# A change to a kernel

A Trainium2 kernel in raw Bass. Each change is traced through the code before it is run; then its result is given, and at the end why.

## The inputs

From the reference program:

~~~python
D_MODEL = 1024
BATCH = 1
SEQ = 1024
DEPTH = 1
MIX_WIDTH = D_MODEL
ATTN_WIDTH = MIX_WIDTH // 2
POOL_WIDTH = MIX_WIDTH - ATTN_WIDTH
HEAD_DIM = 64
N_HEADS = ATTN_WIDTH // HEAD_DIM
POOL_WINDOWS = (2, 4, 8, 16)
N_POOL_GROUPS = len(POOL_WINDOWS)
POOL_GROUP = POOL_WIDTH // N_POOL_GROUPS
D_FF = 4 * D_MODEL
PLE_DIM = 256
Q_BLOCK = 128
LN_EPS = 1e-5
RMS_EPS = 1e-6
DN_ALPHA = float((2 * DEPTH) ** 0.25)
DN_BETA = float((8 * DEPTH) ** -0.25)
PROJ_WIDTH = 3 * ATTN_WIDTH + POOL_WIDTH
_first_inputs = first_inputs
_narrow_inputs = first_inputs
CHUNK = 64
MIX_WIDTH_2 = D_MODEL
CONV_CH = MIX_WIDTH_2 // 2
CONV_WIDTH = 31
CONV_GROUPS = 8
HGRN_WIDTH = MIX_WIDTH_2 - CONV_CH
HGRN_HEADS = 4
HGRN_DK = HGRN_WIDTH // HGRN_HEADS
HGRN_DV = HGRN_WIDTH // HGRN_HEADS
IN_COLS = 2 * CONV_CH + 4 * HGRN_WIDTH
D_FF_2 = 4 * D_MODEL
GN_EPS = 1e-5
_first_inputs_2 = second_inputs
_narrow_inputs_2 = second_inputs
N_MEM = 256
EPS = 1e-6
MLSTM_HEADS = 4
QKV_BLOCK = 4
def setup_inputs(seed=0):
    out = dict(first_inputs(seed))
    for name, value in second_inputs(seed + 1).items():
        if name != "x":
            out[name + "_2"] = value
    for name, value in third_inputs(seed + 2).items():
        if name != "x":
            out[name + "_3"] = value
    return out
def setup_inputs(seed=0):
    import zlib
    import numpy as np
    out = dict(_drawn_inputs(seed))
    spreads = {}
    factors = {'g_norm_3': 2.792, 'conv_b_3': 10.27, 'g_head_3': 5.899, 'g_mem_3': 2.978}
    for name, (base, spread) in spreads.items():
        noise = np.random.default_rng([zlib.crc32(name.encode()), seed]).standard_normal(out[name].shape)
        drawn = base * np.exp(spread * noise) if base else spread * noise
        out[name] = __import__('jax').numpy.asarray(drawn.astype(out[name].dtype))
    for name, factor in factors.items():
        out[name] = (out[name] * factor).astype(out[name].dtype)
    return out
~~~

## The kernel

This version passes the check below. Parts that the changes do not touch are left out, as marked.

~~~python
import numpy as np
import concourse.bass as bass
import concourse.mybir as mybir
F32 = mybir.dt.float32
F32R = mybir.dt.float32r
ALU = mybir.AluOpType
ACT = mybir.ActivationFunctionType
AX = mybir.AxisListType
P = 128
S = 1024
D = 1024
NT = S // P
NK = D // P
HALF = 512
COLS = 512
NBANK = 4
# ... lines 17 to 20 left out
HEAD_DIM = 64
# ... lines 22 to 39 left out
        self.bank_free = sem("bank_free")
# ... lines 41 to 58 left out
    wt = m.wt
# ... lines 60 to 85 left out
def split_products(m, pe, out, lhs, rhs, first, last):
    pe.matmul(out, m.parts(lhs[0]), m.parts(rhs[0]), start=first, stop=False)
    pe.matmul(out, m.parts(lhs[0]), m.parts(rhs[1]), start=False, stop=False)
    return pe.matmul(out, m.parts(lhs[1]), m.parts(rhs[0]), start=False, stop=last)
# ... lines 90 to 100 left out
    wt = m.wt
# ... lines 102 to 129 left out
        self.var_ready, self.root_ready, self.rows_ready, self.turned, self.copied = (
            m.sem(f"{name}_{s}") for s in ("var_ready", "root_ready", "rows_ready", "turned", "copied"))
# ... lines 132 to 181 left out
def pool_steps(m, pool, u, g, w, buf_a, buf_b, diff_ready):
    src, bufs, d = u[:, g, :], [buf_a, buf_b], 1
    while d < w:
# ... lines 185 to 189 left out
        src, bufs, d = dst, bufs[::-1], 2 * d
# ... lines 191 to 200 left out
    wt, norm = m.wt, Norm(m, "ln1", LN_EPS)
    wt.plan([8, 8])
    base = wt.outs
# ... lines 204 to 265 left out
    wt = m.wt
# ... lines 267 to 271 left out
    n0, base = wt.used, wt.outs
# ... lines 273 to 479 left out
def per_layer_embedding(nc, m, a, following):
    wt = m.wt
# ... lines 482 to 484 left out
    base = wt.outs
    p_in, turned, copied, ple_done, ple_free, gate_ready, gated = (m.sem(f"ple_{x}") for x in (
# ... lines 487 to 495 left out
    with nc.Block() as block:
# ... lines 497 to 509 left out
        def _(pe):
            pe.wait_ge(p_in, 32)
            for k in range(2):
                for half in range(2):
                    n = 2 * k + half
                    if n >= 2:
                        pe.wait_ge(copied, n - 1)
# ... lines 517 to 520 left out
            pe.wait_ge(copied, 4)
# ... lines 522 to 578 left out
        def _(act):
            for n in range(4):
                act.wait_ge(turned, n + 1)
                act.activation(p_T[:, n // 2, (n % 2) * HALF:(n % 2 + 1) * HALF], m.bank[:, 6 + n % 2, :],
                               ACT.Copy).then_inc(copied, 1)
            def gate_out(q):
# ... lines 585 to 587 left out
                act.activation(gate[q % 2], m.bank[:, (base + q) % NBANK, :], ACT.Sigmoid).then_inc(gate_ready, 1)
# ... lines 589 to 593 left out
class Tail:
    LAG = 3
    def __init__(self, m, name, kind, gain, offset, gate=None, at=1):
        self.m, self.kind, self.gain, self.offset, self.gate = m, kind, gain, offset, gate
        self.stat_ready, self.root_ready, self.x_ready, self.x_root, self.rows_ready, self.turned, self.copied = (
            m.sem(f"{name}_{s}") for s in ("stat_ready", "root_ready", "x_ready", "x_root", "rows_ready", "turned", "copied"))
# ... lines 600 to 639 left out
    def turn(self, pe, i):
        m = self.m
        pe.wait_ge(self.rows_ready, i + 1)
        for g in range(2):
            if i >= 1:
                pe.wait_ge(self.copied, 2 * i + g - 1)
# ... lines 646 to 655 left out
    def mean_square(self, act, src, i, out, ready):
        m = self.m
        m.act_link(act, act.activation(self.junk[i % 2], src, ACT.Square, accum_out=out[:, 0:1]))
        act.activation(out[:, 1:2], out[:, 0:1], ACT.Sqrt, scale=1.0 / D, bias=m.eps_col(RMS_EPS)).then_inc(ready, 1)
# ... lines 660 to 668 left out
    def scalar_copy(self, act, i):
        m = self.m
        for k in range(NK):
            if k % 4 == 0:
                act.wait_ge(self.turned, 2 * i + k // 4 + 1)
            ins = act.activation(m.xT[:, k, i * P:(i + 1) * P], m.bank[:, 6 + k // 4, (k % 4) * P:(k % 4 + 1) * P],
                                 ACT.Identity, scale=self.gain[:, k:k + 1],
                                 bias=self.offset[:, k:k + 1] if self.offset is not None else 0.0)
            if k % 4 == 3:
                ins.then_inc(self.copied, 1)
# ... lines 679 to 692 left out
def project_2(nc, m, a, following):
    wt = m.wt
    wt.plan([8] * 6)
    base = wt.outs
# ... lines 697 to 702 left out
    with nc.Block() as block:
# ... lines 704 to 716 left out
        def _(act):
            for n in range(48):
                c, o = n // 8, n % 8
                act.wait_ge(wt.mm_done, base + n + 1)
                src = m.bank[:, (base + n) % NBANK, :]
                if c == 4:
                    act.activation(iv[:, o, :], src, ACT.Copy).then_inc(wt.bank_free, 1)
# ... lines 724 to 726 left out
                act.activation(dst, src, func, bias=m.c("b_in_2", 4 * c + o // 2)).then_inc(wt.bank_free, 1)
        @block.gpsimd
        def _(pool):
            for k in range(4):
                pool.wait_ge(wt.bank_free, NBANK + base + 8 + 2 * k + 2)
                pool.tensor_tensor(val[:, k, :], val[:, k, :], gate[:, k, :], ALU.mult).then_inc(gated, 1)
            pool.wait_ge(irow_in, 16)
            for i in range(NT):
                pool.wait_ge(wt.bank_free, NBANK + base + 32 + i + 1)
# ... lines 736 to 762 left out
def group_norm_and_hgrn(nc, m, a):
    wt = m.wt
    y, cv, hg = m.R[2][:, 4:8, :], m.R[2][:, 0:4, :], m.R[2][:, 4:8, :]
    q, sig, g = m.R[3][:, 0:4, :], m.R[3][:, 4:8, :], m.R[4][:, 4:8, :]
    W, X = m.R[1], m.X
# ... lines 768 to 803 left out
    with nc.Block() as block:
# ... lines 805 to 916 left out
        def _(act):
# ... lines 918 to 923 left out
            def root(n):
# ... lines 925 to 927 left out
                act.activation(r, r, ACT.Exp, scale=-0.5).then_inc(s.gn_root, 1)
            def powers(h, l):
# ... lines 930 to 938 left out
                act.activation(side(e, l, 0), side(e, l, 0), ACT.Exp, scale=-1.0).then_inc(s.e_early, 1)
                act.activation(side(e, l, 1), side(e, l, 1), ACT.Exp).then_inc(s.e_late, 1)
            def turned(h):
                for half in range(2):
                    act.wait_ge(s.ke_turned, 2 * h + half + 1)
                    act.activation(half_of(sig[:, h, :], half), m.bank[:, 6 + half, :], ACT.Copy).then_inc(s.ke_copied, 1)
# ... lines 945 to 949 left out
            def roots(h):
                for half in range(2):
# ... lines 952 to 954 left out
                    act.activation(r, r, ACT.Exp, scale=-0.5).then_inc(s.ors_ready, 1)
# ... lines 956 to 959 left out
            for n in range(4):
                act.wait_ge(row_done, n + 1)
                act.activation(half_of(m.gb[:, n // 2, :], n % 2), m.bank[:, n, :], ACT.Copy).then_inc(row_out, 1)
# ... lines 963 to 978 left out
            for n in range(8):
                c = half_of(cv[:, n // 2, :], n % 2)
                act.activation(c, c, ACT.Silu, scale=m.c("gn_gain", n // 2), bias=m.c("gn_bias", n // 2)).then_inc(s.gn_out, 1)
# ... lines 982 to 999 left out
        def _(dve):
# ... lines 1001 to 1006 left out
            for r, (at, name) in enumerate(((16, "g_post_mix"), (40, "g_post_ffn"))):
                col = m.mod[:, at:at + 8]
                m.dve_link(dve, dve.tensor_tensor(col, col, m.cols(name, 0, 8), ALU.mult))
                for k in range(8):
                    dve.tensor_scalar(diag[8 * r + k], m.ident, col[:, k:k + 1], None, ALU.mult).then_inc(diag_ready, 1)
# ... lines 1012 to 1125 left out
def mix_out_2(nc, m, a, following):
    wt = m.wt
# ... lines 1128 to 1130 left out
    base, split0 = wt.outs, m.splits
    with nc.Block() as block:
# ... lines 1133 to 1146 left out
        def _(dve):
# ... lines 1148 to 1153 left out
            for n in range(2):
                for i in range(NT):
                    G = base + 8 * n + i
                    dve.wait_ge(wt.mm_done, G + 1)
                    dve.tensor_copy(m.Y[:, i, n * COLS:(n + 1) * COLS], m.bank[:, G % NBANK, :]).then_inc(wt.bank_free, 1)
                    if n == 1:
                        dve.wait_ge(wt.bank_free, NBANK + G + 1)
# ... lines 1161 to 1164 left out
N_MEM = 256
# ... lines 1166 to 1170 left out
CHUNKS_3 = {"xm": (0, 1), "zm": (2, 3), "om": (4, 5), "qa": 6, "ka": 7, "va": 8, "za": 9, "qx": 10, "zx": 11}
def project_attention(nc, m, a, following):
    wt = m.wt
    wt.plan([8] * 4)
    base = wt.outs
    q, k, va, za = m.R[2][:, 0:4, :], m.R[2][:, 4:8, :], m.va, m.R[3][:, 4:8, :]
# ... lines 1177 to 1183 left out
    with nc.Block() as block:
# ... lines 1185 to 1197 left out
        def _(pe):
            def rope(first):
                def go(g):
# ... lines 1201 to 1203 left out
                    pe.wait_ge(wt.bank_free, NBANK + base + u + 1)
# ... lines 1205 to 1211 left out
        def _(act):
            for n in range(32):
                c, o = n // 8, n % 8
                act.wait_ge(wt.mm_done, base + n + 1)
                src = m.bank[:, (base + n) % NBANK, :]
                if c < 2:
                    act.activation(part(n), src, ACT.Copy, scale=A_DIM ** -0.5 if c == 0 else 1.0).then_inc(wt.bank_free, 1)
                elif c == 2:
                    act.activation(va[:, o, :], src, ACT.Copy).then_inc(wt.bank_free, 1)
                else:
                    act.activation(za[:, o // 2, (o % 2) * HALF:(o % 2 + 1) * HALF], src, ACT.Silu).then_inc(wt.bank_free, 1)
# ... lines 1223 to 1242 left out
            dve.wait_ge(wt.mm_done, base + 24)
            split_weights(dve, m, n0 + 4, spare)
            m.splits += 7
def dilated_attention(nc, m, a, chunks, following):
    wt = m.wt
    wt.plan([8] * 8)
    q, k, va, y = m.R[2][:, 0:4, :], m.R[2][:, 4:8, :], m.va, m.R[3][:, 4:8, :]
    T = m.R[4]
    logc = T[:, 0, :]
    SB, PT = [T[:, 1, :], T[:, 2, :]], [T[:, 3, :], T[:, 4, :]]
    stage = [T[:, 5, 0:HALF], T[:, 5, HALF:S]]
    o_rows = [m.cst[:, 3 + b, :] for b in range(2)]
# ... lines 1255 to 1260 stand in the diff
    MEM = 58
    F.feature = [f for _, f in chunks]
    spare = m.extra[:].rearrange("p (k n) -> p k n", n=COLS)
    rest = [T[:, 6 + b, h * HALF:(h + 1) * HALF] for b in range(2) for h in range(2)] + \
           [m.gb[:, b, h * HALF:(h + 1) * HALF] for b in range(2) for h in range(2)]
    F.high = [[spare[:, j, :] for j in range(NK)], rest]
    NG = 8 * len(chunks)
    units = [(2 * p + odd, t) for p in range(A_HEADS // 2) for t in range(NT) for odd in range(2)]
    N = len(units)
    tab, s_done, max_ready, exp_ready, turned, copied, o_done, rows_ready, o_turned, y_ready = (
        m.sem(f"da_{x}") for x in ("table_in", "scores", "max", "exp", "turned", "copied", "out_done", "out_rows",
                                   "out_turned", "out"))
    F.w_high_ready, F.w_split, staged, m.stage_out = (
        m.sem("da_w_high_ready"), m.sem("da_w_split"), m.sem("da_staged"), [m.sem(f"da_stage_out_{b}") for b in range(2)])
    halves = lambda t: 1 if t < 4 else 2
    turns = [sum(halves(t) for _, t in units[:n + 1]) for n in range(N)]
    st = m.da_stat
    with nc.Block() as block:
        @block.sync
        def _(sp):
            sp.dma_start(logc, a.log_count).then_inc(tab, 16)
            for c in range(wt.issued - wt.used, 2):
                wt.load(sp, m.wbuf, chunk(a.w_in_3, chunks[c][0]))
            for n in range(NG):
                sp.wait_ge(staged, n + 1)
                sp.dma_start(a.f_spill[n], stage[n % 2]).then_inc(m.stage_out[n % 2], 16)
                if n % 8 == 7 and n // 8 + 2 < len(chunks):
                    wt.load(sp, m.wbuf, chunk(a.w_in_3, chunks[n // 8 + 2][0]))
                if n == MEM:
                    for i in range(MEM_T):
                        sp.dma_start(mem[i], a.mem_3[i * P:(i + 1) * P, :]).then_inc(mem_in, 16)
            for ap in following:
                wt.load(sp, m.wbuf, ap)
        @block.tensor
# ... lines 1295 to 1308 stand in the diff
                for g in range(halves(t)):
# ... lines 1310 to 1316 stand in the diff
                h, t = units[n]
                pe.wait_ge(copied, turns[n])
# ... lines 1319 to 1334 stand in the diff
                if 1 <= n <= N:
                    turn(n - 1)
                if n >= 4 and n % 2 == 0:
                    turn_out(n // 2 - 2)
                if 2 <= n < N + 2:
                    out(n - 2)
            wt.used += len(chunks)
            wt.outs += NG
        @block.scalar
        def _(act):
            act.preload_act_table_set("exp_and_others")
            for n in range(N + 1):
                if n < N:
                    w = (units[n][1] + 1) * P
                    act.wait_ge(max_ready, n + 1)
                    act.activation(SB[n % 2][:, 0:w], SB[n % 2][:, 0:w], ACT.Exp, bias=st[:, n % 3, 1:2],
                                   accum_out=st[:, n % 3, 2:3]).then_inc(exp_ready, 1)
                if n < NG:
                    act.wait_ge(wt.mm_done, F.base + n + 1)
# ... lines 1354 to 1365 stand in the diff
                if n >= 1:
                    u = n - 1
                    t = units[u][1]
                    if u >= 2:
                        act.wait_ge(o_done, u - 1)
# ... lines 1371 to 1377 stand in the diff
                act.activation(x[:, 1:2], x[:, 0:1], ACT.Sqrt, bias=m.eps_col(RMS_EPS))
        @block.vector
        def _(dve):
            def logits(n):
                h, t = units[n]
                w = (t + 1) * P
                x = st[:, n % 3]
# ... lines 1385 to 1391 stand in the diff
            def split(c, j):
                low, high = m.wbuf[:, (F.n0 + c) % 2, j, :], F.high[c % 2][j]
                if j == 0:
                    dve.wait_ge(wt.loaded[(F.n0 + c) % 2], 16 * ((F.n0 + c) // 2 + 1))
                    dve.wait_ge(wt.mm_done, F.base + 8 * (c - 1))
                high_part(m, dve, high, low).then_inc(F.w_high_ready, 1)
                dve.wait_ge(F.w_high_ready, 8 * (c - 1) + j + 1)
                low_part(m, dve, high, low).then_inc(F.w_split, 1)
            def rows(n):
                x = st[:, n % 3]
                if n >= 4 and n % 2 == 0:
                    dve.wait_ge(o_turned, n // 2 - 1)
# ... lines 1404 to 1419 stand in the diff
            dve.wait_ge(tab, 16)
            for n in range(N + 3):
                if n >= 3:
                    rows(n - 3)
                if n < N:
                    logits(n)
                if SILU < n <= NG:
                    silu(n - 1)
                if n // 8 + 1 < len(chunks):
                    split(n // 8 + 1, n % 8)
                if n >= 5 and n % 2 == 1:
                    gate((n - 5) // 2)
                if n == N - 2:
# ... lines 1433 to 1441 left out
            gate(N // 2 - 1)
def cross_attention(nc, m, a, following):
    wt = m.wt
    wt.plan([4, MEM_T, 8])
    base = wt.outs
# ... lines 1447 to 1449 left out
    T = m.R[4]
# ... lines 1451 to 1454 left out
    SB, PT = [T[:, 6, :], T[:, 7, :]], [T[:, 0, :], T[:, 1, :]]
    xs = m.xa_stat
    rows, turned, copied, s_done, max_ready, exp_ready, p_ready, w_turned, w_copied, o_done = (
        m.sem(f"xa_{x}") for x in ("rows", "turned", "copied", "scores", "max", "exp",
# ... lines 1459 to 1461 left out
    scale = 128 ** -0.5
# ... lines 1463 to 1465 left out
    OUT_BANK, FILL_BANK = 6, 7
    def product_bank(g):
        return FILL_BANK if g < NT - LAG else (base + 4 + MEM_T + g) % NBANK
    groups = lambda t: t.rearrange("p a (b n) -> p (a b) n", n=HALF)
    with nc.Block() as block:
        @block.sync
        def _(sp):
# ... lines 1473 to 1487 left out
            sp.wait_ge(s_done, NT)
# ... lines 1489 to 1496 left out
        def _(pe):
            for i in range(MEM_T):
                pe.wait_ge(rows, i + 1)
                for g in range(2):
                    if i:
                        pe.wait_ge(copied, 2 * (i - 1) + g + 1)
                    for k in range(4):
                        t = pe.transpose(m.bank[:, 6 + g, k * P:(k + 1) * P], mem[i][:, (4 * g + k) * P:(4 * g + k + 1) * P],
                                         m.ident)
                    t.then_inc(turned, 1)
            pe.wait_ge(copied, 2 * MEM_T)
            pe_feature_chunk(pe, m, memT, width=N_MEM)
            def mem_values(i):
# ... lines 1510 to 1512 left out
                pe.wait_ge(wt.bank_free, NBANK + G)
                for k in range(NK):
                    mm = pe.matmul(m.bank[:, FILL_BANK, :], memT[:, k, i * P:(i + 1) * P], m.wbuf[:, wt.used % 2, k, :],
# ... lines 1516 to 1518 left out
            def product(g):
# ... lines 1520 to 1522 left out
                if g < NT - LAG:
                    pe.wait_ge(wt.bank_free, NBANK + G)
# ... lines 1525 to 1527 left out
                for k in range(NK):
                    low = yd[:, k, t] if k < 4 else y[:, k - 4, t]
                    mm = split_products(m, pe, m.bank[:, product_bank(g), :], [y_high[:, k, t], low],
# ... lines 1531 to 1533 left out
            def scores(t):
                if t == 0:
                    pe.wait_ge(wt.bank_free, NBANK + base + 4)
# ... lines 1537 to 1542 left out
                mm.then_inc(s_done, 1)
            def turn(t):
                pe.wait_ge(p_ready, t + 1)
                for g in range(2):
                    if t:
                        pe.wait_ge(w_copied, 2 * (t - 1) + g + 1)
                    for j in range(4):
                        mm = pe.transpose(m.bank[:, 4 + g, j * P:(j + 1) * P],
                                          SB[t % 2][:, (4 * g + j) * P:(4 * g + j + 1) * P], m.ident)
                    mm.then_inc(w_turned, 1)
            def out(t):
                if t == 0:
                    pe.wait_ge(wt.bank_free, NBANK + base + 4 + MEM_T)
                else:
                    pe.wait_ge(gated, t)
                pe.wait_ge(w_copied, 2 * t + 2)
                for h in range(X_HEADS):
                    for j in range(MEM_T):
                        mm = pe.matmul(m.bank[:, OUT_BANK, h * P:(h + 1) * P], vx[:, j, h * P:(h + 1) * P],
                                       PT[t % 2][:, (2 * h + j) * P:(2 * h + j + 1) * P], start=(j == 0), stop=(j == MEM_T - 1))
                mm.then_inc(o_done, 1)
# ... lines 1564 to 1578 left out
        def _(act):
            for i in range(MEM_T):
                for k in range(NK):
                    if k % 4 == 0:
                        act.wait_ge(turned, 2 * i + k // 4 + 1)
                    ins = act.activation(memT[:, k, i * P:(i + 1) * P], m.bank[:, 6 + k // 4, (k % 4) * P:(k % 4 + 1) * P],
                                         ACT.Copy, scale=m.c("g_mem", k))
                    if k % 4 == 3:
                        ins.then_inc(copied, 1)
# ... lines 1588 to 1590 left out
            for n in range(4):
                G = base + n
                act.wait_ge(wt.mm_done, G + 1)
                act.activation(kx[:, n, :], m.bank[:, G % NBANK, 0:N_MEM], ACT.Copy).then_inc(wt.bank_free, 1)
            for n in range(NT + 1):
                if n < NT:
# ... lines 1597 to 1599 left out
                    for h in range(X_HEADS):
                        ins = act.activation(SB[n % 2][:, h * N_MEM:(h + 1) * N_MEM],
                                             m.bank[:, 2 * (n % 2) + h // 2, (h % 2) * N_MEM:(h % 2 + 1) * N_MEM],
                                             ACT.Exp, scale=scale, bias=xs[:, n % 2, h:h + 1], accum_out=xs[:, n % 2, 4 + h:5 + h])
                    ins.then_inc(exp_ready, 1)
                if n < MEM_T:
                    act.wait_ge(wt.mm_done, base + 4 + n + 1)
                    act.activation(vx[:, n, :], m.bank[:, FILL_BANK, :], ACT.Copy).then_inc(wt.bank_free, 1)
                if n >= 1:
# ... lines 1609 to 1611 left out
                    for g in range(2):
                        act.wait_ge(w_turned, 2 * u + g + 1)
                        act.activation(PT[u % 2][:, g * HALF:(g + 1) * HALF], m.bank[:, 4 + g, :], ACT.Copy).then_inc(w_copied, 1)
        @block.vector
        def _(dve):
            def split(x, hi):
                m.dve_link(dve, high_part(m, dve, hi, x))
                return low_part(m, dve, hi, x)
            def split_w(c, j):
                at = (n0 + 2 + c) % 2
                if j == 0:
                    dve.wait_ge(wt.loaded[at], 16 * ((n0 + 2 + c) // 2 + 1))
                    if c == 0:
                        dve.wait_ge(copied, 2 * MEM_T)
                ins = split(m.wbuf[:, at, 2 * j:2 * j + 2, :], w_high[c][:, 2 * j:2 * j + 2, :])
                ins.then_inc(w_split if c == 0 else m.split_done, 1)
# ... lines 1628 to 1633 left out
            for n in range(NT + LAG):
                if n < NT:
                    x = xs[:, n % 2]
                    dve.wait_ge(s_done, n + 1)
# ... lines 1638 to 1640 left out
                    src = m.bank[:, 2 * (n % 2):2 * (n % 2) + 2, :].rearrange("p b (h n) -> p (b h) n", n=N_MEM)
                    m.dve_link(dve, dve.tensor_reduce(x[:, 0:4], src, AX.X, ALU.max))
                    dve.tensor_scalar(x[:, 0:4], x[:, 0:4], -scale, None, ALU.mult).then_inc(max_ready, 1)
# ... lines 1644 to 1660 left out
                if 2 <= n < NT + 2:
                    u = n - 2
                    o = y[:, :, u * P:(u + 1) * P]
                    hi = y_high[:, 4:8, u * P:(u + 1) * P]
# ... lines 1665 to 1667 left out
                    dve.tensor_tensor(o, m.bank[:, OUT_BANK, :].rearrange("p (h n) -> p h n", n=P), o, ALU.mult).then_inc(gated, 1)
                    dve.wait_ge(gated, u + 1)
                    split(o, hi).then_inc(y_split, 1)
# ... lines 1671 to 1673 left out
def attention_out(nc, m, a, following):
    wt = m.wt
    wt.plan([8])
    base = wt.outs
# ... lines 1678 to 1686 left out
    CW = 4
# ... lines 1688 to 1707 left out
    with nc.Block() as block:
# ... lines 1709 to 1725 left out
        def _(pe):
# ... lines 1727 to 1736 left out
            pe.wait_ge(wt.bank_free, NBANK + wt.outs)
# ... lines 1738 to 1804 left out
        def _(act):
            for k in range(NK):
# ... lines 1807 to 1813 left out
                act.activation(m.gb[:, k % 2, :], xc[k], ACT.Copy, scale=m.c("skip", k)).then_inc(s.sx_ready, 1)
# ... lines 1815 to 1822 left out
            def copy_max(p):
                act.wait_ge(s.gb_done, p + 1)
                act.activation(half_of(Gb[:, p // 2, :], p % 2), m.bank[:, p % 3, :], ACT.Copy).then_inc(s.gb_copied, 1)
            for n, k in enumerate(order):
                for t in range(2):
                    for half in range(2):
                        act.wait_ge(s.blk_done, 4 * n + 2 * t + half + 1)
                        act.activation(half_of((kT, q)[t][:, k, :], half), m.bank[:, 4 + half, :], ACT.Copy).then_inc(s.qk_ready, 1)
                if n == 1:
                    log_rows()
                if n == 4:
                    act.wait_ge(s.turned_a, 1)
                    act.activation(ac, m.bank[:, 3, 0:32], ACT.Copy).then_inc(s.a_cols, 1)
# ... lines 1836 to 1838 left out
                if n == 6:
# ... lines 1840 to 1842 left out
                    act.activation(em, m.bank[:, 3, HALF // 2:HALF // 2 + 32], ACT.Exp, scale=-1.0).then_inc(s.em_cols, 1)
# ... lines 1844 to 1849 left out
        def _(pool):
            pool.wait_ge(s.small_in, 96)
            for n, k in enumerate(order):
                if n:
                    pool.wait_ge(s.v_done, 2 * n)
                for t in range(3):
                    ins = pool.tensor_tensor(bd[t].rearrange("p (b d) -> p b d", d=4),
                                             m.mask4.unsqueeze(2).broadcast_to([P, 32, 4]),
                                             m.blk[:, t, k:k + 1, :].broadcast_to([P, 32, 4]), ALU.mult)
                    ins.then_inc(s.bd_ready, 1)
        @block.vector
        def _(dve):
            def conv(k):
                y = xc[k]
                dve.wait_ge(m.xm_in, 16 * NK)
                ins = dve.tensor_scalar(y, xm[:, k, :], m.c("conv_w", (CW - 1) * 8 + k), m.c("conv_b", k), ALU.mult, ALU.add)
                for lag in range(1, CW):
                    m.dve_link(dve, ins)
                    ins = dve.scalar_tensor_tensor(y[:, lag:S], xm[:, k, 0:S - lag], m.c("conv_w", (CW - 1 - lag) * 8 + k),
                                                   y[:, lag:S], op0=ALU.mult, op1=ALU.add)
                ins.then_inc(s.conv_ready, 1)
# ... lines 1871 to 1919 left out
def mlstm(nc, m, a, following):
    wt = m.wt
    wt.plan([8] * 2)
    base = wt.outs
# ... lines 1924 to 1941 left out
    def little(n, shape):
        lo = little.at
# ... lines 1944 to 1964 left out
    s.h_turned, s.headed, s.skipped, s.y_ready = (
        m.sem("mx_h_turned"), m.sem("mx_headed"), m.sem("mx_skipped"), m.sem("mx_y_ready"))
# ... lines 1967 to 1972 left out
    N = len(units)
# ... lines 1974 to 1990 left out
    with nc.Block() as block:
        @block.sync
        def _(sp):
# ... lines 1994 to 2002 left out
            for j in range(NT):
                if j >= 2:
                    sp.wait_ge(s.skipped, j - 1)
                    load_sx(j)
                    sp.wait_ge(s.y_ready, j - 1)
                sp.wait_ge(s.gated, M_HEADS * (j + 1))
                load_z(j)
            sp.wait_ge(s.av, N)
# ... lines 2011 to 2019 left out
        def _(pe):
            def turn_h(u):
# ... lines 2022 to 2025 left out
                elif u >= IN_LOOP + 2:
                    pe.wait_ge(s.gated, N)
# ... lines 2028 to 2032 left out
            def turns(n):
# ... lines 2034 to 2093 left out
            def products(c, g):
                G = wt.outs
                pe.wait_ge(wt.bank_free, G + 1)
                for kk in range(NK):
                    mm = split_products(m, pe, m.bank[:, G % NBANK, :], [t[:, kk, g * P:(g + 1) * P] for t in (y_high, y)],
# ... lines 2099 to 2101 left out
            pe.wait_ge(s.headed, N - TURN)
            pe.wait_ge(s.w_split, 4)
            tail = list(range(N - TURN, N))
# ... lines 2105 to 2116 left out
        def _(act):
            act.preload_act_table_set(EXP_LN)
            def before(n):
                j, h = units[n]
                if j:
                    if n >= M_HEADS + 2:
                        act.wait_ge(s.qs_ready, n - M_HEADS - 1)
                    act.activation(fade[n % 2], Gb[:, h, j * P:(j + 1) * P], ACT.Exp, scale=-1.0,
# ... lines 2125 to 2128 left out
                act.activation(Dm[n % 2], capped[n % 2], ACT.Exp, scale=-1.0,
                               bias=ac[:, 4 * j + h:4 * j + h + 1]).then_inc(s.decay, 1)
                if n < NU:
# ... lines 2132 to 2134 left out
                    act.activation(kg[n % 2], m.bank[:, n % 2, 0:2 * P], ACT.Copy,
                                   scale=gain[:, 4 * j + h:4 * j + h + 1]).then_inc(s.kg_ready, 1)
            def roots(j):
                act.wait_ge(s.var_ready, j + 1)
                m.act_link(act, act.activation(rstd[:, j % 2], vv[:, j % 2], ACT.Ln))
                act.activation(rstd[:, j % 2], rstd[:, j % 2], ACT.Exp, scale=-0.5).then_inc(s.root, 1)
            def norm(u):
# ... lines 2142 to 2144 left out
                act.activation(x, x, ACT.Identity, scale=rstd[:, j % 2, h:h + 1], bias=shift[:, j % 2, h:h + 1]).then_inc(s.normed, 1)
            def head(u):
                j, h = units[u]
                act.wait_ge(s.h_turned, u + 1)
                for c in range(2):
                    ins = act.activation(y[:, 2 * h + c, j * P:(j + 1) * P], turn_place(u, c), ACT.Copy,
                                         scale=m.c("g_head", 2 * h + c))
                ins.then_inc(s.headed, 1)
            def y_to_high(j):
                act.wait_ge(s.y_ready, j + 1)
                act.activation(m.parts(tile(y_high, j)), tile(y, j), ACT.Copy).then_inc(s.y_high, 1)
            def w_to_high(n):
# ... lines 2157 to 2159 left out
                act.activation(m.parts(w_high[0][:, 2 * n:2 * n + 2, :]), w_low[:, 2 * n:2 * n + 2, :], ACT.Copy).then_inc(s.w_high, 1)
            def after(n):
                if n >= M_HEADS + 1 and n % M_HEADS == 1:
                    roots(n // M_HEADS - 1)
                if NORM <= n < N + NORM:
                    norm(n - NORM)
                if TURN <= n < N + TURN:
# ... lines 2167 to 2171 left out
            for n in range(N + 1):
                if n < N:
# ... lines 2174 to 2176 left out
            norm(N + 1 - NORM)
            head(N + 1 - TURN)
            for u in range(N + 2 - NORM, N):
                norm(u)
            head(N + 2 - TURN)
            y_to_high(5)
            y_to_high(6)
            for u in range(N + 3 - TURN, N):
                head(u)
            y_to_high(7)
            for i in range(NT):
# ... lines 2188 to 2190 left out
                act.activation(xr[:, 1:2], xr[:, 0:1], ACT.Sqrt, scale=1.0 / D, bias=m.eps_col(RMS_EPS)).then_inc(s.x_root, 1)
        @block.vector
        def _(dve):
# ... lines 2194 to 2261 left out
            def close(j):
                dve.wait_ge(s.skipped, j + 1)
                dve.wait_ge(s.z_in[j % 2], 32 * (j // 2 + 1))
                for n in range(2):
                    part = tile(y, j)[:, 4 * n:4 * n + 4, :]
                    ins = dve.scalar_tensor_tensor(part, part, 0.5, z_of(j, n), op0=ALU.mult, op1=ALU.mult)
                    if n == 0:
                        m.dve_link.n += 1
                        ins.then_inc(m.dve_link.sem, 1)
                        dve.wait_ge(m.dve_link.sem, m.dve_link.n)
                ins.then_inc(s.y_ready, 1)
# ... lines 2273 to 2292 left out
            for n in range(N + 1):
                if n + 1 < N:
                    cap(n + 1)
                if n < N:
# ... lines 2297 to 2326 left out
            for i in range(NT):
                add_product(dve, m, i, 1, base + 8).then_inc(wt.bank_free, 1)
                dve.wait_ge(wt.bank_free, NBANK + base + 8 + i + 1)
                dve.sem_inc(s.x_ready, 1)
                if i:
                    final(i - 1)
            final(NT - 1)
def pe_filler(pe, m, F, c, g):
    wt = m.wt
    slot, high = m.wbuf[:, (F.n0 + c) % 2], F.high[c % 2]
    n = 8 * c + g
    if g == 0:
        if c == 0:
# ... lines 2340 to 2347 stand in the diff
            v = [t[:, k, (g % 2) * HALF:(g % 2 + 1) * HALF] for t in (m.X, m.xT)]
# ... lines 2349 to 2355 stand in the diff
    wt.plan([8, 6, 6, 8, 12])
    q, k, v, u, mixT = m.q1, m.k1, m.v1, m.u1, m.mixT
    X, lo, hi = m.R[0], m.R[1], m.R[4]
    rows = m.R[2][:, 0, 0:3 * P].rearrange("p (a n) -> p a n", n=P)
    n_rows_in = 1 + sum(len(x) for x in m.vectors)
    ex = m.extra[:]
    v_high = quarter(m.R[2], 1)
    PW = 3 * P
    by_k = lambda t: t.rearrange("p (k n) -> p k n", n=PW)
    spare = by_k(ex[:, 0:NK * PW])
    early = [by_k(m.R[2][:, at:at + 2, :].rearrange("p a b -> p (a b)")[:, 0:4 * PW]) for at in (2, 6)]
    LATE = 2 * (S + 1) + 3 * S + 2 * HALF
# ... lines 2368 to 2376 left out
    T = X[:].rearrange("p a b -> p (a b)")
# ... lines 2378 to 2383 left out
    units = [(gi, t, odd) for gi, (_, half) in enumerate(groups) for t in range(4 * half, 4 * half + 4) for odd in range(2)]
# ... lines 2385 to 2393 left out
    def where(i):
        n, c = parts[i]
        gi, t, odd = units[n]
# ... lines 2397 to 2399 left out
        return n, c, gi, t, odd, w, at, c == t // 4
# ... lines 2401 to 2425 left out
    s.weights, s.turned, s.copied, s.av_done = (m.sem(f"a1_{x}") for x in ("weights", "turned", "copied", "values_done"))
# ... lines 2427 to 2435 left out
    with nc.Block() as block:
        @block.sync
        def _(sp):
# ... lines 2439 to 2466 left out
            for i in range(4):
                sp.dma_start(hi[:, 4 + i, :], a.x0_spill[i]).then_inc(m.x_again, 16)
            wt.load(sp, m.wbuf, following[1])
        @block.tensor
        def _(pe):
            def turn_x(i):
# ... lines 2473 to 2475 left out
                for g in range(2):
                    if i >= 1:
                        pe.wait_ge(low_x, 2 * (i - 1) + g + 1)
                    for j in range(4):
                        t = pe.transpose(m.bank[:, 6 + g, j * P:(j + 1) * P], X[:, i, (4 * g + j) * P:(4 * g + j + 1) * P],
                                         m.ident)
                    t.then_inc(turned_x, 1)
            def bank_of(x):
                if x >= 2:
                    pe.wait_ge(wt.bank_free, NBANK + x - 1)
                return m.bank[:, 2 + x % 2, :]
            def v_group(i):
# ... lines 2488 to 2491 left out
                for j in range(NK):
                    mm = split_products(m, pe, out, [t[:, j, i * P:(i + 1) * P] for t in (hi, lo)],
                                        [t[:, j, :] for t in (v_high, m.wbuf[:, 0])], j == 0, j == NK - 1)
                mm.then_inc(wt.mm_done, 1)
            def project(c, g, x, piece=None):
# ... lines 2497 to 2500 left out
                for j in range(NK) if piece is None else (2 * piece, 2 * piece + 1):
                    w = [t[:, tile * P:(tile + 1) * P] for t in (pair_high(c, j), slot[:, j])]
                    mm = split_products(m, pe, out, w, [t[:, j, half * HALF:(half + 1) * HALF] for t in (hi, lo)],
# ... lines 2504 to 2512 left out
            def scores(i):
                n, c, gi, t, odd, w, at, top = where(i)
                pair, half = groups[gi]
                b = 64 * odd
                if t == 0 and odd == 0:
                    pe.wait_ge(wt.bank_free, NBANK + (12, 18, 26, 34)[pair])
# ... lines 2519 to 2522 left out
            def turn(i):
                n, c, gi, t, odd, w, at, top = where(i)
                pe.wait_ge(s.weights, i + 1)
                if i >= 2:
                    pe.wait_ge(s.copied, i - 1)
                for j in range(w // P):
                    mm = pe.transpose(m.bank[:, 4 + i % 2, j * P:(j + 1) * P], hit[n % 3][:, at + j * P:at + (j + 1) * P], m.ident)
                mm.then_inc(s.turned, 1)
            def values(i):
                n, c, gi, t, odd, w, at, top = where(i)
                h, b = 2 * groups[gi][0] + odd, 64 * odd
                pe.wait_ge(s.copied, i + 1)
# ... lines 2535 to 2583 left out
        def _(act):
# ... lines 2585 to 2588 left out
            def high(i):
                for g in range(2):
                    act.wait_ge(turned_x, 2 * i + g + 1)
                    act.activation(m.parts(hi[:, 4 * g:4 * g + 4, i * P:(i + 1) * P]),
                                   m.bank[:, 6 + g, :].rearrange("p (k n) -> p k n", n=P), ACT.Copy).then_inc(high_x, 1)
            def v_out(i):
                act.wait_ge(wt.mm_done, i + 1)
                act.activation(v[:, i, :], m.bank[:, 2 + i % 2, :], ACT.Copy).then_inc(wt.bank_free, 1)
            def project_out(c, g, x):
                tile, half = g // 2, g % 2
                act.wait_ge(wt.mm_done, x + 1)
                act.activation((q, k, u)[tile][:, c, half * HALF:(half + 1) * HALF], m.bank[:, 2 + x % 2, :], ACT.Copy,
                               scale=HEAD_DIM ** -0.5 if tile == 0 else 1.0).then_inc(wt.bank_free, 1)
            def pooled_out(g, half, x):
                act.wait_ge(wt.mm_done, x + 1)
                act.activation(mixT[:, 4 + g, half * HALF:(half + 1) * HALF], m.bank[:, 2 + x % 2, :],
                               ACT.Copy, scale=m.c("pool_scale", g)).then_inc(wt.bank_free, 1)
            def sigmoids(i):
                n, c, gi, t, odd, w, at, top = where(i)
# ... lines 2608 to 2620 left out
            def copy(i):
                n, c, gi, t, odd, w, at, top = where(i)
# ... lines 2623 to 2625 left out
                act.activation(aT[i % 2][:, 0:w], m.bank[:, 4 + i % 2, 0:w], ACT.Copy).then_inc(s.copied, 1)
            def take(gi):
# ... lines 2628 to 2632 left out
                act.activation(mixT[:, pair, half * HALF:(half + 1) * HALF], m.bank[:, 6 + gi % 2, :], ACT.Copy).then_inc(s.out_taken, 1)
            def rms(gi):
                act.wait_ge(s.ss_done, gi + 1)
                m.act_link(act, act.activation(sq, m.bank[:, 6 + gi % 2, :], ACT.Ln, bias=m.eps_col(RMS_EPS)))
                act.activation(sq, sq, ACT.Exp, scale=-0.5).then_inc(s.rs_ready, 1)
            def mix_high(j):
                if j < 3:
                    act.wait_ge(s.mixed, 2 * j + 2)
                act.wait_ge(wt.bank_free, NBANK + {0: 36, 1: 36, 2: 36, 4: 36, 5: 36, 6: 38}[j])
                act.activation(m.parts(lo[:, j, :]), mixT[:, j, :], ACT.Copy).then_inc(m.mix_high, 1)
            def w_out_high(j):
                act.wait_ge(wt.loaded[1], 16 * 3)
                act.activation(m.parts(quarter(hi, 0)[:, 2 * j:2 * j + 2]), m.wbuf[:, 1, 2 * j:2 * j + 2, :],
                               ACT.Copy).then_inc(w_out_high_ready, 1)
# ... lines 2647 to 2689 left out
        def _(dve):
# ... lines 2691 to 2725 left out
            def cap(i):
                n, c, gi, t, odd, w, at, top = where(i)
# ... lines 2728 to 2731 left out
            def weights(i):
                n, c, gi, t, odd, w, at, top = where(i)
# ... lines 2734 to 2752 left out
            dve.sem_inc(wt.bank_free, NBANK)
# ... lines 2754 to 2797 left out
            for n, j in enumerate((3, 7)):
                if j == 3:
                    dve.wait_ge(s.mixed, 8)
                else:
                    dve.wait_ge(wt.bank_free, NBANK + 40)
                m.dve_link(dve, high_part(m, dve, lo[:, j, :], mixT[:, j, :]))
                low_part(m, dve, lo[:, j, :], mixT[:, j, :]).then_inc(m.mix_split, 1)
        @block.gpsimd
        def _(pool):
            for g, w in enumerate(POOL_WINDOWS):
                pool.wait_ge(wt.bank_free, NBANK + (14, 20, 28, 36)[g])
# ... lines 2809 to 2865 left out
        m.wt = Weights(nc, sem)
# ... lines 2867 to 2879 left out
        m.ident, m.ones, m.cap, m.headmean = (m.cst[:, t, :] for t in (0, 1, 5, 6))
# ... lines 2881 to 2884 left out
        m.bank = nc.alloc_psum_tensor("banks", [P, 8, HALF], F32)
# ... lines 2886 to 2907 left out
        m.va = m.R[3][:, 0:4, :].rearrange("p a (b n) -> p (a b) n", n=COLS)
# ... lines 2909 to 2997 left out
~~~

## The check

Each version is built for the chip and then run in the instruction-level simulator with its race detector on. The run must end, and the outputs must be finite and agree with the reference within bounds. A version can fail by a data race, a semaphore race, a deadlock, NaN or inf, wrong values, a read of memory that it has not written, or a refusal by the build. The simulator fills memory that was never written with NaN and refuses most reads of bytes that still belong to an earlier tile. The race detector takes semaphore waits and drains, with what follows from them, as order. Queue order serves between TensorE's matmuls and transposes, except in the row-tile case below; on another engine it does not order a compute instruction's write after an earlier compute instruction's read, whatever the distance. It also counts as data races, when nothing orders them, two engines on one PSUM bank and 32-partition quadrant, reads included; two matmuls from different row tiles of one tiling mode into one bank and quadrant; and two Pool instructions in which different Q7 cores both read or both write the same 16 partitions, the cores being counted from each operand's start partition. A wait on an engine's compute instruction covers its earlier compute instructions. Most reads of SBUF or PSUM bytes last written under another tensor's name are refused, padding included.

## Change 1, to the kernel above

~~~diff
--- before.py
+++ after.py
@@ -1255,6 +1255,7 @@
     F = Names()
     F.n0, F.base, F.split0 = wt.used, wt.outs, m.splits
     GATE, SILU = 32, 48
+    OUT_BANK, FILL_BANK = 6, 7
     half_open = m.sem("da_half_open")
     mem_in, mem_square = m.sem("da_mem_in"), m.sem("da_mem_square")
     mem = [m.extra[:, i * S:(i + 1) * S] for i in range(MEM_T)]
@@ -1295,14 +1296,17 @@
         def _(pe):
             def scores(n):
                 h, t = units[n]
-                b, w = 64 * (h % 2), (t + 1) * P
+                w = (t + 1) * P
                 if n >= 1:
                     pe.wait_ge(max_ready, n)
                 for lo in range(0, w, HALF):
                     hi = min(w, lo + HALF)
-                    mm = pe.matmul(m.bank[:, lo // HALF, 0:hi - lo], q[b:b + 64, h // 2, t * P:(t + 1) * P],
-                                   k[b:b + 64, h // 2, lo:hi], start=True, stop=True)
-                mm.then_inc(s_done, 1)
+                    for odd in range(2):
+                        b = 64 * odd
+                        mm = pe.matmul(m.bank[:, 2 * odd + lo // HALF, 0:hi - lo], q[b:b + 64, h // 2, t * P:(t + 1) * P],
+                                       k[b:b + 64, h // 2, lo:hi], start=True, stop=True)
+                        if hi == w:
+                            mm.then_inc(s_done, 1)
             def turn(n):
                 h, t = units[n]
                 pe.wait_ge(exp_ready, n + 1)
@@ -1310,7 +1314,7 @@
                     if n >= 1:
                         pe.wait_ge(copied, turns[n - 1])
                     for j in range(4 * g, min(t + 1, 4 * g + 4)):
-                        mm = pe.transpose(m.bank[:, 2 + g, (j % 4) * P:(j % 4 + 1) * P],
+                        mm = pe.transpose(m.bank[:, 4 + g, (j % 4) * P:(j % 4 + 1) * P],
                                           SB[n % 2][:, j * P:(j + 1) * P], m.ident)
                     mm.then_inc(turned, 1)
             def out(n):
@@ -1319,16 +1323,16 @@
                 if n >= 1:
                     pe.wait_ge(rows_ready, n)
                 for j in range(t + 1):
-                    mm = pe.matmul(m.bank[:, 4, 0:64], PT[n % 2][:, j * P:(j + 1) * P], va[:, j, h * 64:(h + 1) * 64],
+                    mm = pe.matmul(m.bank[:, OUT_BANK, 0:64], PT[n % 2][:, j * P:(j + 1) * P], va[:, j, h * 64:(h + 1) * 64],
                                    start=(j == 0), stop=(j == t))
                 mm.then_inc(o_done, 1)
             def turn_out(g):
                 pe.wait_ge(rows_ready, 2 * g + 2)
                 if g:
                     pe.wait_ge(y_ready, g)
-                pe.transpose(m.bank[:, 5, 0:P], o_rows[g % 2], m.ident).then_inc(o_turned, 1)
+                pe.transpose(m.bank[:, OUT_BANK, P:2 * P], o_rows[g % 2], m.ident).then_inc(o_turned, 1)
             for n in range(N + 3):
-                if n < N:
+                if n < N and n % 2 == 0:
                     scores(n)
                 if n < NG:
                     pe_filler(pe, m, F, n // 8, n % 8)
@@ -1354,12 +1358,12 @@
                     if n >= 2:
                         act.wait_ge(m.stage_out[n % 2], 16 * (n // 2))
                     if n >= SILU:
-                        act.activation(stage[n % 2], m.bank[:, 6 + n % 2, :], ACT.Tanh, scale=0.5).then_inc(half_open, 1)
+                        act.activation(stage[n % 2], m.bank[:, FILL_BANK, :], ACT.Tanh, scale=0.5).then_inc(half_open, 1)
                     else:
                         if n >= GATE:
-                            ins = act.activation(stage[n % 2], m.bank[:, 6 + n % 2, :], ACT.Tanh, scale=0.5)
+                            ins = act.activation(stage[n % 2], m.bank[:, FILL_BANK, :], ACT.Tanh, scale=0.5)
                         else:
-                            ins = act.activation(stage[n % 2], m.bank[:, 6 + n % 2, :], ACT.Copy)
+                            ins = act.activation(stage[n % 2], m.bank[:, FILL_BANK, :], ACT.Copy)
                         ins.then_inc(staged, 1)
                         act.wait_ge(staged, n + 1)
                         act.sem_inc(wt.bank_free, 1)
@@ -1371,7 +1375,7 @@
                     for g in range(halves(t)):
                         w = min(t + 1 - 4 * g, 4) * P
                         act.wait_ge(turned, (turns[u - 1] if u else 0) + g + 1)
-                        act.activation(PT[u % 2][:, g * HALF:g * HALF + w], m.bank[:, 2 + g, 0:w], ACT.Copy).then_inc(copied, 1)
+                        act.activation(PT[u % 2][:, g * HALF:g * HALF + w], m.bank[:, 4 + g, 0:w], ACT.Copy).then_inc(copied, 1)
             for i in range(MEM_T):
                 x = m.xa_stat[:, i, 8:12]
                 act.wait_ge(mem_square, i + 1)
@@ -1385,7 +1389,7 @@
                 dve.wait_ge(s_done, n + 1)
                 if n >= 2:
                     dve.wait_ge(turned, turns[n - 2])
-                src = m.bank[:, 0:2, :].rearrange("p b n -> p (b n)")[:, 0:w]
+                src = m.bank[:, 2 * (n % 2):2 * (n % 2) + 2, :].rearrange("p b n -> p (b n)")[:, 0:w]
                 m.dve_link(dve, dve.tensor_tensor_reduce(SB[n % 2][:, 0:w], src, logc[:, (7 - t) * P:(7 - t) * P + w],
                                                          1.0, -3e38, ALU.add, ALU.max, x[:, 0:1]))
                 dve.tensor_scalar(x[:, 1:2], x[:, 0:1], -1.0, None, ALU.mult).then_inc(max_ready, 1)
@@ -1404,16 +1408,16 @@
                 dve.wait_ge(exp_ready, n + 1)
                 m.dve_link(dve, dve.reciprocal(x[:, 3:4], x[:, 2:3]))
                 dve.wait_ge(o_done, n + 1)
-                dve.tensor_scalar(o_rows[n // 2 % 2][:, 64 * (n % 2):64 * (n % 2) + 64], m.bank[:, 4, 0:64], x[:, 3:4], None,
+                dve.tensor_scalar(o_rows[n // 2 % 2][:, 64 * (n % 2):64 * (n % 2) + 64], m.bank[:, OUT_BANK, 0:64], x[:, 3:4], None,
                                   ALU.mult).then_inc(rows_ready, 1)
             def gate(g):
                 h, t = units[2 * g]
                 o = y[:, h // 2, t * P:(t + 1) * P]
                 dve.wait_ge(o_turned, g + 1)
-                dve.tensor_tensor(o, m.bank[:, 5, 0:P], o, ALU.mult).then_inc(y_ready, 1)
+                dve.tensor_tensor(o, m.bank[:, OUT_BANK, P:2 * P], o, ALU.mult).then_inc(y_ready, 1)
             def silu(n):
                 dve.wait_ge(half_open, n - SILU + 1)
-                dve.scalar_tensor_tensor(stage[n % 2], stage[n % 2], 1.0, m.bank[:, 6 + n % 2, :], op0=ALU.add,
+                dve.scalar_tensor_tensor(stage[n % 2], stage[n % 2], 1.0, m.bank[:, FILL_BANK, :], op0=ALU.add,
                                          op1=ALU.mult).then_inc(staged, 1)
                 dve.wait_ge(staged, n + 1)
                 dve.sem_inc(wt.bank_free, 1)
@@ -2340,8 +2344,8 @@
             pe.wait_ge(m.split_done, F.split0)
         else:
             pe.wait_ge(F.w_split, 8 * c)
-    if n >= 2:
-        pe.wait_ge(wt.bank_free, NBANK + F.base + n - 1)
+    if n >= 1:
+        pe.wait_ge(wt.bank_free, NBANK + F.base + n)
     for k in range(NK):
         if F.feature[c]:
             w = [t[:, (g // 2) * P:(g // 2 + 1) * P] for t in (high[k], slot[:, k, :])]
@@ -2349,7 +2353,7 @@
         else:
             w = [t[:, k, g * P:(g + 1) * P] for t in (m.X, m.xT)]
             v = [high[k], slot[:, k, :]]
-        mm = split_products(m, pe, m.bank[:, 6 + n % 2, :], w, v, k == 0, k == NK - 1)
+        mm = split_products(m, pe, m.bank[:, 7, :], w, v, k == 0, k == NK - 1)
     mm.then_inc(wt.mm_done, 1)
 def embed_attention_1(nc, m, a, following):
     wt = m.wt
~~~

### Trace

1. The diff, hunk by hunk.
   - Adds `OUT_BANK, FILL_BANK = 6, 7`.
   - `scores(n)` now runs for even n only. It produces both heads of a pair, odd 0 into banks 0-1 and odd 1 into banks 2-3, with one `s_done` increment for each.
   - `turn` writes banks 4-5 instead of 2-3.
   - `out` writes bank 6, columns 0:64 (was bank 4). `turn_out` writes bank 6, columns 128:256 (was bank 5).
   - ScalarE reads the filler from bank 7 only, and `PT` copies from banks 4-5.
   - `logits` reads banks 2*(n%2) and +1. `rows` and `gate` both read bank 6. `silu` reads bank 7.
   - `pe_filler` uses bank 7, waiting `NBANK + F.base + n` from n = 1.

2. Scores: shapes and counts. `units` runs odd innermost, so units n and n+1 (n even) share t and h // 2, and the slices `q[b:b+64, h // 2, ...]` with b = 0 and 64 are the two heads.
   - t = 0: w = 128, one pass, and both matmuls have hi == w. `s_done` goes to 1, then 2.
   - t = 3: w = 512 = hi, again one pass.
   - t = 4: w = 640. The pass lo = 0 has hi = 512 and gives no increment. The pass lo = 512 gives two.
   - `logits(n)` waits `s_done >= n + 1`. For even n this is the odd 0 matmul, for odd n the odd 1 matmul. Over N units the sum is N.

3. Do the two row tiles meet in one bank? Row tile 0 writes only banks 0-1 in `scores`, and row tile 64 only banks 2-3. The Trainium skill's PSUM page makes two row tiles a collision only in the same bank and quadrant, so the pair is separate. The increments come from matmuls, which complete in program order by its TensorE page.

4. Are banks 0-3 free for the next pair? `scores(2)` waits `max_ready >= 2`, that is logits(0) and logits(1), which read banks 0-1 and 2-3. `scores(n)` in general waits for every logits up to n-1, whose reduce precedes the increment. Ordered.

5. Does the paired issue deadlock?
   - scores(4) waits for logits(3), in VectorE trip 3. That needs `s_done >= 4` (given by scores(2)) and turn(1) (TensorE trip 2).
   - VectorE trip 3 also runs rows(0), needing out(0) from TensorE trip 2.
   - In trip 4, rows(1) needs out(1) from TensorE trip 3.
   - None points forward. At the end, n = N and above issue no scores, and the last pair was issued at N-2.

6. Banks 4-5: `turn(n)` waits `copied >= turns[n-1]`, so every earlier ScalarE copy from 4-5 is finished. ScalarE waits `turned` per g before reading. In unit n the g = 0 write of bank 4 and the g = 1 write of bank 5 touch different banks, so the copy of bank 4 may overlap the transposes into bank 5.

7. Filler in bank 7. Filler n waits `bank_free >= NBANK + base + n`, which means group n-1 is evacuated.
   - n = 1: ScalarE adds one after `staged`.
   - n = 49: silu(48), in VectorE trip 49, adds it. It waits `half_open >= 1` from ScalarE trip 48. Before it in trip 49 come rows(46) (out(46), TensorE trip 48) and logits(49) (scores(48)). All are reachable before filler 49, so the tighter wait does not hang. `silu` reads bank 7 after ScalarE's tanh, through `half_open`, and the next filler waits for silu's increment.
   - The first write of bank 7 at n = 0 depends on earlier phases whose lines are left out, so no claim is made.

8. Bank 6 now serves two TensorE writers and two VectorE readers. First, `turn_out(g)` against `rows`: it waits `rows_ready >= 2g + 2`, so rows(2g+1) has finished. The next out follows in the TensorE queue. It also waits `y_ready >= g`, covering gate(g-1). The transposed columns 128:256 and the product columns 0:64 are disjoint, and `turn_out` falls between closed accumulation groups, so no partial sum is lost.

9. Next, `out` against `gate`. Is every `out` write of bank 6 ordered with gate's read of bank 6? Take g = 0.
   - TensorE trip 4: turn(3), `turn_out(0)` with `o_turned` = 1, then out(2).
   - TensorE trip 5: no scores; filler 5; turn(4); then out(3).
   - VectorE trip 5, in order: rows(2), logits(5), split(1, 5), gate(0).
   - rows(2) waits `o_done >= 3`, so gate(0) comes after out(2). That half is closed.
   - out(3) waits `copied >= turns[3]` and `rows_ready >= 3`. The third `rows_ready` increment is rows(2), at the head of VectorE trip 5, before gate(0).

10. Does another wait in front of out(3) reach gate(0)?
   - Filler 5 waits `bank_free >= NBANK + base + 5`: ScalarE's evacuation of group 4. `w_split` is waited for only at g == 0 of a chunk, so not here.
   - turn(4) waits `exp_ready >= 5`, which comes from logits(4) in VectorE trip 4, and `copied >= turns[3]`.
   - The copy for unit 3 is in ScalarE trip 4 and waits `o_done >= 2` and `turned`.
   - `y_ready`, the only increment gate(0) makes, is waited for by `turn_out(1)` in TensorE trip 6, after out(3).
   No path leads from gate(0) to out(3).
   In the other direction, gate(0) waits only `o_turned >= 1`, and the waits before it in trip 5 are `o_done >= 3`, `s_done >= 6` (scores(4)), `turned >= turns[3]` and those of split. None requires out(3).

11. So the matmul of out(3), writing bank 6 columns 0:64 on 128 partitions, and the VectorE `tensor_tensor` reading bank 6 columns 128:256 are unordered. The bytes are disjoint, but the PSUM page makes any two engines on one bank and quadrant a collision whichever columns they touch, and the check counts it so. The former banks 4 and 5 kept these two apart. The pattern repeats as out(2g+3) against gate(g) for each middle g. At g = 20 silu(44) does not exist yet, and at g = 22 silu(48) in trip 49 precedes gate(22) in the queue, so silu orders nothing after gate either.

12. Weighing. Pairing of scores, banks 0-5 and the one-bank filler all close by their waits. The shared bank 6 does not: out(3) and gate(0) have no wait between them in either direction, on every schedule. Values would stay right in the simulator since the columns differ, and no cycle was found, so the race detector should speak first, with a PSUM bank conflict between TensorE and VectorE.

Verdict before the run: it fails with a data race (chance of passing: 4 in 100).

### Result

The version failed with a data race.

~~~text
PsumBankConflict: PSUM bank conflict (core 0): PE WRITE(banks) and the earlier DVE READ(banks) both use PSUM bank 6, partitions 0-31, and nothing orders them: the earlier instruction is DVE instruction #1894 and engine PE is only synchronized with DVE instructions through #1888.
Prior Instruction I-18140 : DVE TensorTensor wait:S[da_out_turned]>=1 out=[dt.float32@region3_set+4096:[[8192, 128], [1, 128]]] in=[dt.float32@banks_set+3200:[[4096, 128], [1, 128]], dt.float32@region3_set+4096:[[8192, 128], [1, 128]]] op=AluOpType.mult  update:S[da_out]++1
Current Instruction I-14896 :  PE Matmult wait:S[da_out_rows]>=3 out=[dt.float32@banks_set+3072:[[4096, 128], [1, 64]]] in=[dt.float32@region3_set+64:[[8192, 128], [1, 64]], dt.float32@region4_set+4096:[[8192, 128], [1, 128]]] start_tensor_calc=True stop_tensor_calc=False tile_size=(128, 128) tile_position=(0, 0) 
~~~

## Trying a fix

Steps 9 to 11 found this fault: DVE instruction #1894, updating `da_out`, is `gate(0)`; the PE Matmult with `da_out_rows` >= 3 is `out(3)`. PE is synchronized only through DVE #1888, before the gate. Each odd `out(2g+3)` needs `y_ready >= g + 1`; even ones follow `turn_out`.

~~~diff
--- before.py
+++ after.py
@@ -1323,4 +1323,6 @@
                 if n >= 1:
                     pe.wait_ge(rows_ready, n)
+                if n >= 3 and n % 2 == 1:
+                    pe.wait_ge(y_ready, (n - 1) // 2)
                 for j in range(t + 1):
                     mm = pe.matmul(m.bank[:, OUT_BANK, 0:64], PT[n % 2][:, j * P:(j + 1) * P], va[:, j, h * 64:(h + 1) * 64],
~~~

`out(3)` now waits for `gate(0)`, and the same holds for every later odd unit. The new risk is a deadlock: `gate(g)` sits in VectorE trip 2g+5 and needs `out(2g+2)`, `turn_out(g)`, `scores(2g+4)` and, late, filler 2g+4, all issued by TensorE trip 2g+4, before `out(2g+3)`. No cycle shows. The left-out lines at n == N - 2 and the first use of bank 7 remain a small risk. Chance of passing: 90 in 100.

The patched version passed the check.

The pass confirms that the fault is gone and that the check finds no second one behind it; the patched version was not run on a chip. The patch cures it with one wait, which lets `gate(g)` finish before `out(2g+3)` starts, so it gives up that overlap. The forecast's "trip 2g+5" does not hold for the last gate, `gate(N // 2 - 1)`, which runs after the loop; no `out` follows it.

## Why change 1 failed

The rule that decides comes from the check and the Trainium skill's PSUM page: two engines conflict on one bank and 32-partition quadrant when nothing orders their accesses, whichever columns they use. Before the change, `out` wrote bank 4 and `gate` read bank 5, so the two needed no wait between them.

A run on a chip could go wrong: by that page an overlap raises `PSUM_COLLISION` and mostly gives the reader wrong data.

The trace in hindsight. The trace's forecast was right; steps 9 to 11 decided it.

One list in step 10 is short: "the waits before it in trip 5 are `o_done >= 3`, `s_done >= 6`" leaves out `exp_ready >= 3` in `rows(2)`. That wait needs only unit 2's exponential, so it adds no path from `out(3)`.

Step 7 left the first write of bank 7 open because earlier phases are left out. The patched version keeps the paired scores, the one-bank filler and the shared bank 6, so none of them fails the check once the wait is there.

To carry over. When two PSUM results that had separate banks are packed into disjoint columns of one, check every access to either result by one engine, reads included, against every access to the other by a different engine for an order between them, because the bank and quadrant decide, not the columns.
